# A change to a kernel

A Trainium2 kernel in raw Bass. Each change is traced through the code before it is run; then its result is given, and at the end why.

## The inputs

From the reference program:

~~~python
D_MODEL = 1024
BATCH = 1
SEQ = 512
DEPTH = 1
N_HEADS = 8
N_KV_HEADS = 2
HEAD_DIM = 64
GQA_GROUP = N_HEADS // N_KV_HEADS
ATTN_DIM = N_HEADS * HEAD_DIM
KV_DIM = N_KV_HEADS * HEAD_DIM
WINDOW = 128
ATTN_BLOCK = 128
ROT_DIM = HEAD_DIM // 4
ROPE_THETA = 500000.0
CONV_DIM = D_MODEL // 2
CONV_WIDTH = 3
SPLIT_SIZES = (ATTN_DIM, KV_DIM, KV_DIM, CONV_DIM, CONV_DIM, CONV_DIM, D_MODEL, D_MODEL)
PROJ_WIDTH = sum(SPLIT_SIZES)
SPLIT_POINTS = tuple(int(v) for v in np.cumsum(SPLIT_SIZES)[:-1])
N_GROUPS = 4
EXPERTS_PER_GROUP = 8
N_EXPERTS = N_GROUPS * EXPERTS_PER_GROUP
TOP_K = 2
D_FF_EXPERT = D_MODEL // 4
MOE_BLOCK = 128
NORM_EPS = 1e-6
MASK_VALUE = -1e30
DEPTH_2 = 2
GRID_W = 64
Q_BLOCK = 128
ROPE_THETA_2 = 10000.0
EPS = 1e-6
A_HEADS = 8
A_KV_HEADS = 2
B_HEADS = 8
B_Q_RANK = 384
B_KV_RANK = 256
B_NOPE = 64
B_ROPE = 32
B_V = 64
C_HEADS = 16
C_WIN_ROWS = 8
C_WIN_COLS = 16
D_FF = 4 * D_MODEL
A_Q = A_HEADS * HEAD_DIM
A_KV = A_KV_HEADS * HEAD_DIM
def setup_inputs(seed=0):
    out = dict(first_inputs(seed))
    for name, value in second_inputs(seed + 1).items():
        if name != "x":
            out[name + "_2"] = value
    return out
def setup_inputs(seed=0):
    import zlib
    import numpy as np
    out = dict(_drawn_inputs(seed))
    spreads = {}
    factors = {'q_norm_g': 7.567,
     'k_norm_g': 8.0,
     'attn_sink': 8.0,
     'b_router_group': 7.907,
     'b_router_expert': 5.142,
     'norm_mix_2': 4.155,
     'ev_a_q_norm_2': 8.0,
     'ev_a_k_norm_2': 8.0,
     'ev_b_q_norm_2': 8.0,
     'ev_b_kv_norm_2': 8.0,
     'od_rpb_2': 7.115}
    for name, (base, spread) in spreads.items():
        noise = np.random.default_rng([zlib.crc32(name.encode()), seed]).standard_normal(out[name].shape)
        drawn = base * np.exp(spread * noise) if base else spread * noise
        out[name] = __import__('jax').numpy.asarray(drawn.astype(out[name].dtype))
    for name, factor in factors.items():
        out[name] = (out[name] * factor).astype(out[name].dtype)
    return out
~~~

## The kernel

This version passes the check below. Parts that the changes do not touch are left out, as marked.

~~~python
from contextlib import ExitStack
import numpy as np
import concourse.bass as bass
from concourse import mybir
F = mybir.dt.float32
R = mybir.dt.float32r
I32 = mybir.dt.int32
U32 = mybir.dt.uint32
ALU = mybir.AluOpType
ACT = mybir.ActivationFunctionType
AX = mybir.AxisListType.X
T = 512
D = 1024
KB = 1024
BASE = 16512
EPS = 1e-6
NEG = -1e30
CAP = 64
NE = 32
NP = NE // 2
IN1, CONV, GATE, OUT1 = 0, 6, 18, 50
IN2, LOWC, ROT, UQ, UK, UV, EVO = 58, 64, 69, 70, 78, 82, 83
FFN0, QKV, ODO, FFN1, END = 91, 155, 179, 187, 251
KBS = [(0, 2), (0, 3), (1, 4), (2, 4)]
PACKED = [(0, 0), (0, 128), (2, 0), (3, 128)]
# ... lines 26 to 32 stand in the diff
    if n > 0:
        e.wait_ge(sem, n)
class Steps:
    def __init__(self, sem):
        self.sem, self.n = sem, 0
    def add(self, instruction):
# ... lines 39 to 49 stand in the diff
    def scores(self, s):
        return 2 * (s % self.sets)
    def columns(self, kb):
        qs = [b for b in range(4) if self.kbs[b][0] <= kb < self.kbs[b][1]]
        return qs[0] * 128, (qs[-1] + 1) * 128
def program(nc, A):
    ctx = ExitStack()
    with ctx:
        def sem(name):
            return ctx.enter_context(nc.semaphore(name))
        def at(name, shape, dt, kb):
            return nc.alloc_sbuf_tensor_at(name, shape, dt, offset=BASE + int(kb * KB))
        banks = ctx.enter_context(nc.psum_tensor("bank", [128, 8, 512], F))
        bank = [banks[:, i, :] for i in range(8)]
        X = at("X", [128, 8, T], F, 0)
        H = [at(f"H{i}", [128, 2, 8, T], R, 16 + 32 * i) for i in range(2)]
        raw = [at(f"raw{i}", [128, 1024], F, 80 + 4 * i) for i in range(6)]
        whi = [at(f"whi{i}", [128, 1024], R, k) for i, k in enumerate((104, 112, 116))]
        wlo = [at(f"wlo{i}", [128, 1024], R, k) for i, k in enumerate((108, 120, 124))]
        ident = at("ident", [128, 128], F, 128)
        ones = at("ones", [128, 128], F, 128.5)
        bones = at("bones", [128, 128], F, 129)
        permF = at("permF", [128, 128], F, 129.5)
        permA = at("permA", [128, 128], F, 130)
        permB = at("permB", [128, 128], F, 130.5)
        triu = at("triu", [128, 128], F, 131)
        vec = at("vec", [128, 128], F, 131.5)
        st = [at(f"st{i}", [128, 16], F, 132 + i / 16) for i in range(4)]
# ... lines 78 to 106 left out
        PbF = [at(f"PbF{i}", [128, 384], F, k) for i, k in enumerate((138, 139.5, 141, 142.5, 156, 157.5))]
# ... lines 108 to 111 left out
        GU = [at(f"GU{i}", [128, 8, 512], F, k) for i, k in enumerate((64, 144, 16, 32, 80, 176, 112))]
        DN = [at(f"DN{i}", [128, 2, 1024], F, k) for i, k in enumerate((48, 56, 96, 104, 192, 168))]
# ... lines 114 to 117 left out
        hb = [at(f"hb{i}", [128, D], F, k) for i, k in enumerate((140, 164))]
        hT = at("hT", [128, 8, 128], F, 160)
        yb = [at(f"yb{i}", [128, D], F, k) for i, k in enumerate((136, 200))]
# ... lines 121 to 135 left out
        L = small("L", 4, 36)
        best = {n: [small(n + c, 4, 1 if c in "mi" else w) for c in ("m", "d", "x", "i", "o")]
                for n, w in (("g", 4), ("u", 8), ("v", 8))}
        gd, gs, pg = small("gd", 4, 4), small("gs", 4, 1), small("pg", 4, 1)
        ei4, ein, e2, osum = small("ei4", 4, 4, 8), small("ein", 4, 8), small("e2", 4, 8), small("osum", 4, 8)
        dd, ex = small("dd", 4, 1), small("ex", 4, 1)
        AK, AS = small("AK", 2, 4, 32), small("AS", 4, 32)
        tmp, rr, ok = small("tmp", 2, 4, 32), small("rr", 2, 4), small("ok", 2, 4)
        dn, gt, gk, gov = small("dn", 4, 1), small("gt", 2, 4), small("gk", 2, 4), small("gov", 2, 4)
        flag = small("flag", 8)
        ropeA = at("ropeA", [128, 2, T], F, 156)
        ropeB = [at("ropeB0", [128, T], F, 160), at("ropeB1", [128, T], F, 204)]
        turnQ = [at(f"turnQ{i}", [128, T], F, 156 + 2 * i) for i in range(2)]
        qA = at("qA", [128, 4, T], F, 144)
        kA = at("kA", [128, T], F, 152)
        vA = at("vA", [128, 4, 128], F, 154)
        CH = at("CH", [128, 2, 5, T], R, 182)
        KR = at("KR", [128, T], F, 202)
        ZA = [[at(f"w{n}{i}", [128, T], F, k + 2 * i) for i in range(2)] for n, k in (("z", 162), ("s", 166), ("n", 170))]
        facc = [at(f"facc{i}", [128, T], F, 76 + 2 * i) for i in range(2)]
        r2 = at("r2", [128, T], F, 74)
        fq = [at(f"fq{i}", [128, T], F, 178 + 2 * i) for i in range(2)]
        PTA = [[at("PTA0", [128, 4, T], F, 162), at("PTA1", [128, 4, T], F, 170)],
               [at("PTA2", [128, 4, T], F, 26), at("PTA3", [128, 4, T], F, 34)]]
        PbA = [at(f"PbA{i}", [128, T], F, k) for i, k in enumerate((56, 58, 60, 62, 72, 138))]
        qB = [at(f"qB{i}", [128, T], F, k) for i, k in enumerate((16, 18, 20, 22, 24, 42, 44, 46))]
        kB = at("kB", [128, 8, T], F, 162)
# ... lines 163 to 169 stand in the diff
        kC = at("kC", [128, 8, T], F, 160)
        vC = at("vC", [128, 4, D], F, 176)
        rb8 = at("rb8", [128, T], F, 196)
# ... lines 173 to 185 stand in the diff
        def col(name, i=0):
            c = VEC[name] + i
            return vec[:, c:c + 1]
        def turned(h, PT, b):
            lo, hi = h.kbs[b]
            if h is hF:
                r, c = PACKED[b]
                return PT[:, r:r + hi - lo, c:c + 128]
            return PT[:, lo:hi, b * 128:(b + 1) * 128]
        def turned_keys(h, PT, kb):
            q0, q1 = h.columns(kb)
            if h is hF:
                n = (0, 256, 640, 1024)[kb]
                return PT[:, :, :].rearrange("p r c -> p (r c)")[:, n:n + q1 - q0]
            return PT[:, kb, q0:q1]
        def gate_bank(c):
            return 2 if c == GATE else (0, 1, 6, 3, 4, 5, 2, 7)[(c - 19) % 8]
        def late_bank(c):
            return (c - IN2) % 4 if c < LOWC + 3 else 4 if c == UK + 3 else (2, 3, 6)[(c - 67) % 3]
        def conv_bank(c):
            return c % 4 if c < CONV + 3 else (2, 3, 6)[c % 3]
        def by_row(ap):
            return ap.rearrange("p (r b c) -> p r b c", b=4, c=16)
        def blocked(ap):
            return ap.rearrange("p (b r c) -> p r b c", b=4, c=16)
        attn_hi, attn_lo = (lambda i: H1[:, i, :]), (lambda i: H1[:, 4 + i, :])
        conv_hi, conv_lo = (lambda i: H1[:, 8 + i, :]), (lambda i: H1[:, 12 + i, :])
# ... lines 213 to 221 left out
        s_hi, s_lo, s_tile, s_free = sem("split_hi"), sem("split_lo"), sem("tile_done"), sem("bank_freed")
# ... lines 223 to 226 left out
        s_vt, s_vnat = sem("v_turned"), sem("v_natural")
        s_score, s_mx, s_ng, s_ex, s_es = sem("scores"), sem("row_max"), sem("sink_less_max"), sem("exps"), sem("sink_exp")
        s_rs, s_nm, s_tr, s_ptv, s_pta = sem("row_scale"), sem("probs"), sem("probs_turned"), sem("pt_even"), sem("pt_odd")
        s_pv, s_oh, s_ol = sem("values"), sem("out_hi"), sem("out_lo")
# ... lines 231 to 252 left out
        def product(e, c, n, tiles):
            e.wait_ge(s_lo, c + 1)
            count = len(tiles)
            for k, (hi, lo) in enumerate(tiles):
                last = three(e, bank[n][:, :], c, k, 128, hi, lo, k == 0, k == count - 1)
            last.then_inc(s_tile, 1)
        def products(e, cs, ns, tiles, k0, k1, ready, n0):
            for k in range(k0, k1):
                e.wait_ge(ready, n0 + k + 1)
                hi, lo = tiles[k]
                for c, n in zip(cs, ns):
                    if k == 0:
                        e.wait_ge(s_lo, c + 1)
                    last = three(e, bank[n][:, :], c, k, 128, hi, lo, k == 0, k == 7)
                    if k == 7:
                        last.then_inc(s_tile, 1)
# ... lines 269 to 289 left out
            after(e, s_sin, g - 1)
            e.matmul(bank[6 + i % 2][:, :], perm[:, :], m[:, :], start=True, stop=True).then_inc(s_perm, 1)
        def heads_tensor(e, h, q, k, v, v_ready, ready, PT, Pb):
            def values(pi, part):
                out = bank[h.out_banks[pi % len(h.out_banks)]]
                g = h.pair0 + pi
                if 0 in part:
                    e.wait_ge(s_ptv, (h.unit0 + 8 * pi + 8) // 2)
                    e.wait_ge(s_pta, (h.unit0 + 8 * pi + 8) // 2)
                    if pi >= len(h.out_banks):
                        e.wait_ge(s_ol, g - len(h.out_banks) + 1)
                    v_ready(pi)
                for kb in part:
                    q0, q1 = h.columns(kb)
                    for hd in range(2):
                        last = e.matmul(out[64 * hd:64 * hd + 64, q0:q1], v(pi, kb, hd), turned_keys(h, PT[pi % 2][hd], kb),
                                        start=kb == 0, stop=kb == 3, skip_group_check=h.kbs is KBS)
                if 3 in part:
                    last.then_inc(s_pv, 1)
            for t in range(h.end):
                if t < h.n:
                    pi, b = h.step(t)
                    lo, hi = h.kbs[b]
                    for hd in range(2):
                        if t >= h.sets:
                            e.wait_ge(s_mx if h.mask else s_ex, h.unit0 + 2 * (t - h.sets) + hd + 1)
                        ready(pi, hd, b)
# ... lines 317 to 328 stand in the diff
                        for j in range(hi - lo):
                            last = e.transpose(out[:, j * 128:(j + 1) * 128], pb[:, j * 128:(j + 1) * 128], ident[:, :])
                        last.then_inc(s_tr, 1)
                    if pi:
                        values(pi - 1, (b,))
            yield h.end
            values(h.pairs - 1, range(4))
        def n_tiles(Hn):
            return [(Hn[:, 0, i, :], Hn[:, 1, i, :]) for i in range(8)]
        def tensor_front(e):
            n1 = n_tiles(H[0])
            products(e, (0, 1), (0, 1), n1, 0, 8, s_hlo, 0)
            product(e, 2, 2, n1)
            e.wait_ge(s_const, 176)
            square_sum(e, 0)
            for i in range(5):
                after(e, s_free, i)
                product(e, 3 + i, (3 + i) % 4, n1)
                if i >= 1:
                    if i == 2:
                        e.wait_ge(s_rbc, 1)
                    rotate_mm(e, i - 1, i - 1, permF, ZF[2][(i - 1) % 2])
                head_sum(e, i, i, ZF[1][i % 2])
            e.wait_ge(s_free, 5)
            product(e, 8, conv_bank(8), n1)
            rotate_mm(e, 4, 4, permF, ZF[2][0])
            e.wait_ge(s_free, 7)
# ... lines 356 to 362 left out
            for t in heads_tensor(
                    e, hF, lambda pi, hd, b: qF[64 * hd:64 * hd + 64, pi, b * 128:(b + 1) * 128],
                    lambda pi, hd, lo, hi: kF[64 * hd:64 * hd + 64, lo * 128:hi * 128],
                    lambda pi, kb, hd: vF[:, kb, 64 * hd:64 * hd + 64], lambda pi: e.wait_ge(s_vnat, 1), ready, PTF, PbF):
                if t < hF.end:
# ... lines 368 to 376 left out
            for i in range(8):
                for j, tiles in enumerate((n1, n1, cv_tiles, at_tiles)):
# ... lines 379 to 383 left out
                    if c == GATE + 3:
                        e.wait_ge(s_ol, 4)
# ... lines 386 to 392 left out
            products(e, (50, 51), (0, 1), m_tiles, 0, 8, s_mlo, 0)
# ... lines 394 to 521 left out
        def tensor_back(e):
            n3 = n_tiles(H[0])
            e.wait_ge(s_comb, 3)
            products(e, (58, 59, 60), (0, 1, 2), n3, 0, 8, s_hlo, 8)
# ... lines 526 to 548 left out
            for t in heads_tensor(
                    e, hA, lambda pi, hd, b: qA[64 * hd:64 * hd + 64, pi, b * 128:(b + 1) * 128],
                    lambda pi, hd, lo, hi: kA[64 * hd:64 * hd + 64, lo * 128:hi * 128],
                    lambda pi, kb, hd: vA[:, kb, 64 * hd:64 * hd + 64], lambda pi: e.wait_ge(s_vnat, 2), ready_a, PTA, PbA):
# ... lines 553 to 566 left out
                if 7 <= t < hA.end:
# ... lines 568 to 574 left out
                if t == hA.end:
# ... lines 576 to 580 left out
                    last.then_inc(s_fc, 1)
                    e.wait_ge(s_ptv, 32)
                    product(e, UK + 3, late_bank(UK + 3), ckv)
            def ready_b(pi, hd, b):
                if b == hd == 0:
                    if pi == 0:
                        e.wait_ge(s_kc, 2)
                        e.wait_ge(s_fcol, 1)
                    e.wait_ge(s_free, UK + pi + 1)
                if pi == hd == 0 and b == 1:
                    e.wait_ge(s_free, UK + 3)
            for t in heads_tensor(
                    e, hB, lambda pi, hd, b: qB[2 * pi + hd][:, b * 128:(b + 1) * 128],
                    lambda pi, hd, lo, hi: kB[:, 2 * pi + hd, lo * 128:hi * 128],
                    lambda pi, kb, hd: vB[:, kb, 64 * (2 * pi + hd):64 * (2 * pi + hd) + 64],
                    lambda pi: e.wait_ge(s_vb, 4), ready_b, PTB, PbB):
                if t == 1:
                    e.wait_ge(s_lo, UV + 1)
                    for b, n in enumerate(UV_BANKS):
                        if n == 5:
                            e.wait_ge(s_ol, 8)
                        if n == 4:
                            e.wait_ge(s_free, UK + 4)
                        i = 0
                        for k in range(2):
                            hi, lo = (CH[:, a, 3 + k, b * 128:(b + 1) * 128] for a in range(2))
                            wh, wl = (w[UV % 3][:, k * 512:(k + 1) * 512] for w in (whi, wlo))
                            for x, w in ((hi, wh), (lo, wh), (hi, wl)):
# ... lines 609 to 621 stand in the diff
            ffn_tensor(e, FFN0, n4, 3)
            products(e, (QKV, QKV + 1), (0, 1), n5, 0, 8, s_hlo, 24)
            square_sum(e, 4)
            def value_tile(i):
                e.wait_ge(s_free, freed(QKV + 16 + i))
                after(e, s_vnat, i if i >= 2 else 0)
                turn_four(e, bank[4 + i % 2], lambda b: tm[i % 2][:, b * 128:(b + 1) * 128], ident[:, :]).then_inc(s_vt, 1)
            for i in range(2, 23):
                c = QKV + i
                e.wait_ge(s_free, freed(c - 4))
# ... lines 632 to 656 stand in the diff
            square_sum(e, 6)
        def project_tensor(e, c0, tiles, nxt, f0, n0):
            for i in range(2, 8):
                c = c0 + i
                if i == 2:
                    e.wait_ge(s_pta, 48 if c0 == EVO else 80)
                    e.wait_ge(s_ptv, 48 if c0 == EVO else 80)
                if i >= 4:
                    e.wait_ge(s_free, freed(c - 4))
                product(e, c, i % 4, tiles)
            e.wait_ge(s_free, freed(c0 + 5))
            products(e, (f0, f0 + 1), (0, 1), nxt, 0, 8, s_hlo, n0)
        def ffn_tensor(e, f0, tiles, j):
            e.wait_ge(s_rbc, j)
            square_sum(e, j)
            u_tiles = n_tiles(U)
            for q in range(4):
                for i in range(8):
                    c = f0 + 16 * q + i
                    if q == 0 and i < 2:
                        continue
                    e.wait_ge(s_free, freed(c - 4))
                    product(e, c, i % 4, tiles)
                g = (0 if f0 == FFN0 else 32) + 8 * q
                for i in range(8):
                    c = f0 + 16 * q + 8 + i
                    e.wait_ge(s_free, freed(c - 4))
                    if i == 0:
                        products(e, (c,), (0,), u_tiles, 0, 8, s_ulo, g)
# ... lines 686 to 698 left out
        def scale_hi(e, n, i, Hn, gname):
            e.activation(Hn[:, 0, i, :], X[:, i, :], ACT.Identity, bias=0.0, scale=col(gname, i)).then_inc(s_hhi, 1)
# ... lines 701 to 707 left out
        def root(e, j, n, fine):
            e.wait_ge(s_ssq, j + 1)
            own_act.add(e.activation(rbc[:, :], bank[n][:, :], ACT.Ln, bias=col("eps"), scale=1.0 / D))
            e.wait_ge(own_act.sem, own_act.n)
            e.activation(rbc[:, :], rbc[:, :], ACT.Exp, scale=-0.5).then_inc(s_rexp if fine else s_rbc, 1)
            if fine:
                e.wait_ge(s_rexp, 1 if j == 2 else 3)
                e.activation(acc[:, :], rbc[:, :], ACT.Square).then_inc(s_rexp, 1)
        def head_square(e, i, g, Z):
            e.activation(Z[1][i % 2][:, :], Z[0][i % 2][:, :], ACT.Square).then_inc(s_zsq, 1)
        def head_root(e, i, g, Z, fine):
            s = Z[1][i % 2]
            e.wait_ge(s_bones, g + 1)
            own_act.add(e.activation(s[:, :], bank[4 + i % 2][:, :], ACT.Ln, bias=col("eps"), scale=1.0 / 64))
            e.wait_ge(own_act.sem, own_act.n)
            e.activation(s[:, :], s[:, :], ACT.Exp, scale=-0.5).then_inc(s_hrt, 1)
            if fine:
                e.wait_ge(s_hrt, g + 1)
                e.activation(Z[2][i % 2][:, :], s[:, :], ACT.Square).then_inc(s_hrt2, 1)
        def heads_scalar(e, h, PT, Pb, hi_out, view=None):
            def out(pi):
                src = bank[h.out_banks[pi % len(h.out_banks)]][:, :]
                e.wait_ge(s_pv, h.pair0 + pi + 1)
                e.copy(hi_out(pi), view(src) if view else src).then_inc(s_oh, 1)
            for t in range(h.end):
                if t < h.n:
                    pi, b = h.step(t)
                    lo, hi = h.kbs[b]
# ... lines 736 to 745 stand in the diff
                    if h.sink:
# ... lines 747 to 753 stand in the diff
                    e.wait_ge(s_tr, h.unit0 + 2 * u + 2)
                    if pi >= 2:
                        e.wait_ge(s_pv, h.pair0 + pi - 1)
                    e.copy(turned(h, PT[pi % 2][1], b),
                           bank[TURN_BANKS[1]][:, 0:(hi - lo) * 128].rearrange("p (k q) -> p k q", q=128)
                           ).then_inc(s_pta, 1)
                    if b == 3 and pi:
                        out(pi - 1)
            yield h.end
            out(h.pairs - 1)
        def scalar_front(e):
            e.preload_act_table_set("natural_log_exp_and_others")
            e.wait_ge(s_vec, 16)
            for i in range(8):
                e.wait_ge(s_x[i], 16)
                scale_hi(e, 0, i, H[0], "g1")
                if i in (0, 3, 6):
                    split_hi(e, i // 3)
            for i in range(8):
                square(e, 0, i)
            split_hi(e, 4)
            root(e, 0, 7, False)
            for i in range(5):
                e.wait_ge(s_free, i + 1)
                head_square(e, i, i, ZF)
                split_hi(e, 5 + i)
                head_root(e, i, i, ZF, False)
            def conv_mid(i):
                e.wait_ge(s_u, i + 1)
                e.activation(cf[3 * (i % 2) + 2][:, :], upad[i % 2][:, 1:T + 1], ACT.Identity, bias=col("cvb", i),
                             scale=col("cv1", i)).then_inc(s_cv1, 1)
# ... lines 785 to 814 left out
            own_act.add(e.activation(rc, bank[4][:, 0:4], ACT.Ln, bias=col("eps"), scale=1.0 / D))
            e.wait_ge(own_act.sem, own_act.n)
            e.activation(rc, rc, ACT.Exp, scale=-0.5).then_inc(s_rbc, 1)
            e.wait_ge(s_rbc, 2)
            e.wait_ge(s_tile, OUT1 + 8)
            for n in range(8):
                b, hf = n // 2, n % 2
                e.wait_ge(s_rowt, n + 1)
                e.activation(rows[b][:, hf * 512:(hf + 1) * 512], bank[n % 4][:, :], ACT.Copy, bias=0.0,
                             scale=rc[:, b:b + 1]).then_inc(s_rows, 1)
# ... lines 825 to 831 left out
        def scalar_experts(e):
            e.preload_act_table_set("silu_and_others")
            for p in range(NP):
# ... lines 835 to 841 left out
                e.activation(yb[p % 2][:, 0:512], bank[5][:, :], ACT.Copy, bias=0.0,
                             scale=gslot[:, p:p + 1]).then_inc(s_ya, 1)
# ... lines 844 to 853 left out
        def scalar_back(e):
# ... lines 855 to 866 left out
            def factor_in(i):
                src = bank[late_bank(LOWC + i)][:, :]
                e.wait_ge(s_tile, LOWC + i + 1)
                e.activation(CH[:, 0, i, :], src, ACT.Identity, bias=0.0, scale=col("bg", i)).then_inc(s_ch, 1)
# ... lines 871 to 880 left out
            for t in heads_scalar(e, hA, PTA, PbA, lambda i: H[1][:, 0, i, :]):
# ... lines 882 to 887 left out
                if t == 5 or 8 <= t < hA.end:
                    split_hi(e, UQ + 2 if t == 5 else UQ - 5 + t)
                if t == 5:
                    for a, w in ((0, 384), (1, 256)):
                        e.wait_ge(s_fmean, a + 1)
                        own_act.add(e.activation(fq[a][:, :], facc[a][:, :], ACT.Ln, bias=col("eps"), scale=1.0 / w))
                        e.wait_ge(own_act.sem, own_act.n)
                        e.activation(fq[a][:, :], fq[a][:, :], ACT.Exp, scale=-0.5).then_inc(s_froot, 1)
                if t == hA.end:
                    for odd in range(2):
                        p0 = 0 if odd else 64
                        e.wait_ge(s_rope, 11)
                        e.wait_ge(s_pv, 7)
                        e.copy(kB[p0:p0 + 64, :, :].rearrange("p (h o) t -> p h o t", o=2)[:, :, odd, :],
                               KR[p0:p0 + 64, :].unsqueeze(1).to_broadcast([64, 4, T])).then_inc(s_kc, 1)
            for t in heads_scalar(e, hB, PTB, PbB, lambda i: H[1][:, 0, 4 + i, :]):
                if t == 1:
                    e.wait_ge(s_fcol, 1)
                    for b in range(4):
                        e.wait_ge(*((s_tile, UV + 1) if b == 3 else (s_uv, b + 1)))
                        e.activation(vB[:, b, :], bank[UV_BANKS[b]][:, :], ACT.Copy, bias=0.0,
                                     scale=fcol[:, b:b + 1]).then_inc(s_vb, 1)
                    split_hi(e, EVO + 1)
                if t == hB.end:
# ... lines 912 to 914 left out
            split_hi(e, QKV + 4)
            root(e, 4, 7, True)
            for i in range(2, 23):
                split_hi(e, QKV + i + 2)
            for t in heads_scalar(e, hC, PTC, PbC, lambda i: by_row(H[0][:, 0, i, :]), blocked):
                if t == 1:
                    split_hi(e, QKV + 25)
                if t == hC.end:
                    split_hi(e, ODO + 2)
            project_scalar(e, ODO, 5, H[1], "gf1")
            ffn_scalar(e, FFN1, 5, None, None)
            root(e, 6, 7, False)
        def project_scalar(e, c0, j, Hn, gname):
            for i in range(8):
                split_hi(e, c0 + max(i + 2, 4))
                e.wait_ge(s_free, freed(c0 + i))
                if i == 0 and c0 == ODO:
# ... lines 932 to 937 left out
        def ffn_scalar(e, f0, j, Hn, gname):
            root(e, j, 7, False)
            for q in range(4):
                for i in range(8):
                    c = f0 + 16 * q + i
                    split_hi(e, max(c + 2, f0 + 4))
                    n = freed(c)
# ... lines 945 to 953 left out
                for i in range(8):
                    c = f0 + 16 * q + 8 + i
                    split_hi(e, c + 2)
                    if q == 3:
                        e.wait_ge(s_free, freed(c))
# ... lines 959 to 996 left out
                e.wait_ge(s_hrt2, g - 4)
                own(e, newton(e, bank[4 + i % 2], 64, m, s, s))
            else:
                e.wait_ge(s_hrt, g + 1)
            e.scalar_tensor_tensor(m[:, :], z[:, :], col(gname), s[:, :], ALU.mult, ALU.mult).then_inc(s_qn, 1)
        def rotate(e, i, g, sin, z, s, out):
            e.wait_ge(s_perm, g + 1)
            e.tensor_tensor(s[:, :], bank[6 + i % 2][:, :], sin, ALU.mult).then_inc(s_sin, 1)
            e.wait_ge(s_cos, g + 1)
            e.wait_ge(s_sin, g + 1)
            e.tensor_tensor(out, z[:, :], s[:, :], ALU.add).then_inc(s_rope, 1)
        def natural(e, n, g, out, w=128):
            e.wait_ge(s_vt, g + 1)
            e.tensor_copy(out, bank[n][:, 0:4 * w].rearrange("p (a b) -> p a b", b=w)).then_inc(s_vnat, 1)
        def heads_vector(e, h, PT, Pb, mask, mask_ready, lo_out, hi_in, view=None):
            def out(pi):
                src = bank[h.out_banks[pi % len(h.out_banks)]][:, :]
                e.wait_ge(s_oh, h.pair0 + pi + 1)
                e.tensor_tensor(lo_out(pi), view(src) if view else src, hi_in(pi).bitcast(F),
                                ALU.subtract).then_inc(s_ol, 1)
            for t in range(h.end):
                if t < h.n:
                    pi, b = h.step(t)
                    lo, hi = h.kbs[b]
                    nk = (hi - lo) * 128
                    s = st[t % 4]
                    if t >= 4:
# ... lines 1024 to 1033 stand in the diff
                                                   scalar=first, op0=ALU.add, op1=ALU.min,
                                                   accum_out=s[:, hd:hd + 1]).then_inc(s_mx, 1)
                    else:
                        e.wait_ge(s_score, h.unit0 + 2 * t + 2)
                        e.tensor_reduce(s[:, 0:2], banks[:, h.scores(t):h.scores(t) + 2, :], AX, ALU.max,
                                        negate=True).then_inc(s_mx, 2)
                    if h.sink:
                        e.wait_ge(s_mx, h.unit0 + 2 * t + 2)
                        e.tensor_tensor(s[:, 6:8], s[:, 0:2],
                                        nsink[:, :].rearrange("p (a b) -> p a b", b=4)[:, :, pi], ALU.subtract
                                        ).then_inc(s_ng, 1)
                yield t
                if 1 <= t <= h.n:
                    s = st[(t - 1) % 4]
                    e.wait_ge(s_ex, h.unit0 + 2 * t)
                    if h.sink:
# ... lines 1050 to 1056 stand in the diff
                    e.wait_ge(s_tr, h.unit0 + 2 * u + 1)
                    if pi >= 2:
                        e.wait_ge(s_pv, h.pair0 + pi - 1)
                    e.tensor_copy(turned(h, PT[pi % 2][0], b),
                                  bank[TURN_BANKS[0]][:, 0:(hi - lo) * 128].rearrange("p (k q) -> p k q", q=128)
                                  ).then_inc(s_ptv, 1)
                    if b == 3 and pi:
                        out(pi - 1)
            yield h.end
            out(h.pairs - 1)
        def residual(e, c, n):
            e.wait_ge(s_tile, c + 1)
            after(e, s_free, freed(c) - 1)
            i = n[1]
            e.tensor_tensor(X[:, i, :], X[:, i, :], bank[n[0]][:, :], ALU.add).then_inc(s_free, 1)
        def vector_front(e):
            e.wait_ge(s_vec, 16)
            own(e, e.tensor_scalar(nsink[:, :], vec[:, VEC["sink"]:VEC["sink"] + 8], -1.0, None, ALU.mult))
            own(e, e.tensor_scalar(col("akg"), col("akg"), 0.125, None, ALU.mult))
            for i in range(8):
                scale_lo(e, 0, i, H[0], "g1")
                if i in (0, 3, 6):
                    split_lo(e, i // 3)
            for i in range(8):
                add_square(e, 0, i)
            split_lo(e, 4)
            e.wait_ge(s_rbc, 1)
# ... lines 1084 to 1124 left out
            for t in heads_vector(e, hF, PTF, PbF, lambda hd, b: maskF[:, 128 if b == 0 else 0:256 if b == 3 else 384],
# ... lines 1126 to 1137 left out
                if t == hF.end:
# ... lines 1139 to 1318 left out
        def vector_back(e):
# ... lines 1320 to 1362 left out
            for t in heads_vector(e, hA, PTA, PbA, None, None, lambda i: H[1][:, 1, i, :], lambda i: H[1][:, 0, i, :]):
# ... lines 1364 to 1401 left out
                    c = UQ + t - 9
                    e.wait_ge(s_tile, c + 1)
                    e.tensor_tensor(qB[t - 9][:, :], bank[late_bank(c)][:, :], turnQ[(t - 9) % 2][:, :],
                                    ALU.mult).then_inc(s_free, 1)
                if 10 <= t < 15:
                    factor_root(1, t - 10)
                if t == hA.end:
                    e.wait_ge(s_fc, 1)
                    e.tensor_copy(fcol, bank[1][:, 0:4]).then_inc(s_fcol, 1)
                    e.wait_ge(s_pv, 7)
                    e.wait_ge(s_frdy, 2)
                    for i in range(4):
                        e.wait_ge(s_tile, UK + i + 1)
                        for odd in range(2):
                            p0 = 64 * odd
                            last = e.tensor_tensor(kB[p0:p0 + 64, 2 * i + odd, :], bank[late_bank(UK + i)][p0:p0 + 64, :],
                                                   fq[1][p0:p0 + 64, :], ALU.mult)
                        last.then_inc(s_free, 1)
            for t in heads_vector(e, hB, PTB, PbB, None, None, lambda i: H[1][:, 1, 4 + i, :], lambda i: H[1][:, 0, 4 + i, :]):
                if t == 1:
                    split_lo(e, EVO + 1)
                if t == hB.end:
                    split_lo(e, EVO + 2)
            project_vector(e, EVO, 3, H[0], "gf0", 16)
            ffn_vector(e, FFN0, 3, H[1], "gm1", 24)
            split_lo(e, QKV + 4)
            fine_root(e, 2, 7)
# ... lines 1429 to 1461 stand in the diff
            ffn_vector(e, FFN1, 5, None, None, 0)
            e.wait_ge(s_rbc, 7)
            for i in range(8):
                e.wait_ge(s_free, freed(END - 8 + i))
                e.scalar_tensor_tensor(X[:, i, :], X[:, i, :], col("gfin", i), rbc[:, :], ALU.mult,
                                       ALU.mult).then_inc(s_fin, 1)
        def project_vector(e, c0, j, Hn, gname, n):
            for i in range(8):
                split_lo(e, c0 + max(i + 2, 4))
                residual(e, c0 + i, (i % 4, i))
                scale_lo(e, n, i, Hn, gname)
                add_square(e, j, i)
            split_lo(e, c0 + 12)
        def ffn_vector(e, f0, j, Hn, gname, n):
            e.wait_ge(s_rbc, j + 1)
            for q in range(4):
                for i in range(8):
                    c = f0 + 16 * q + i
                    g = (0 if f0 == FFN0 else 32) + 8 * q + i
                    split_lo(e, max(c + 2, f0 + 4))
                    a, b = fu[2 * (i % 2)], fu[2 * (i % 2) + 1]
                    e.wait_ge(s_tile, c + 1)
                    after(e, s_usq, g - 1)
                    e.scalar_tensor_tensor(a[:, :], bank[i % 4][:, :], 0.0, rbc[:, :], ALU.max, ALU.mult).then_inc(s_free, 1)
                    e.wait_ge(s_uhi, g + 1)
                    e.tensor_tensor(U[:, 1, i, :], b[:, :], U[:, 0, i, :].bitcast(F), ALU.subtract).then_inc(s_ulo, 1)
                for i in range(8):
                    c = f0 + 16 * q + 8 + i
                    split_lo(e, c + 2)
                    residual(e, c, (i % 4, i))
                    if q == 3:
                        if Hn is not None:
                            scale_lo(e, n, i, Hn, gname)
                        add_square(e, j + 1, i)
        def rotate_cos(e, i, g, cos, m, z):
            e.wait_ge(s_qn if g < 10 else s_free, g + 1 if g < 10 else ROT + 1)
            e.tensor_tensor(z[:, :], m[:, :], cos, ALU.mult).then_inc(s_cos, 1)
        def heads_pool(e, h, Pb):
            for t in range(h.n):
                lo, hi = h.kbs[h.step(t)[1]]
# ... lines 1502 to 1508 stand in the diff
        def gpsimd_front(e):
            e.memset(zero[:, :], 0.0).then_inc(s_zset, 1)
            e.wait_ge(s_tab, 32)
            for i in range(5):
                rotate_cos(e, i, i, ropeF[:, 0, :], ZF[2][i % 2], ZF[0][i % 2])
            for t in heads_pool(e, hF, PbF):
                pass
            e.wait_ge(s_acc, 14)
            e.memset(hb[0][:, :], 0.0).then_inc(s_zset, 1)
            e.wait_ge(s_zset, 2)
            e.wait_ge(s_hrow, 64)
            e.wait_ge(s_idx, 2)
            gather(e, 0)
            e.memset(hb[1][:, :], 0.0).then_inc(s_zset, 1)
            e.wait_ge(s_zset, 3)
            gather(e, 1)
        def gather(e, p):
            e.indirect_dma_start(
                out=hb[p % 2][:, :], out_offset=None, in_=A["hrow"],
                in_offset=bass.IndirectOffsetOnAxis(ap=idx[:, 0, p:p + 1], axis=0), bounds_check=T - 1,
                oob_is_err=False).then_inc(s_hb[p % 2], 16)
        def gpsimd_experts(e):
            e.wait_ge(s_zero, 128)
            for p in range(NP):
                if p + 2 < NP:
                    e.wait_ge(s_ht, 2 * p + 2)
                    gather(e, p + 2)
# ... lines 1536 to 1545 left out
        def gpsimd_back(e):
# ... lines 1547 to 1553 left out
            for h, Pb in ((hB, PbB), (hC, PbC)):
                for t in heads_pool(e, h, Pb):
# ... lines 1556 to 1662 left out
        def sync_back(e):
# ... lines 1664 to 1670 left out
            load(e, QKV + 28)
            e.wait_ge(s_free, freed(QKV + 7))
# ... lines 1673 to 1675 left out
            load(e, QKV + 31)
# ... lines 1677 to 1717 left out
VECS = [("eps", 1), ("g1", 8), ("g2", 8), ("gm0", 8), ("gf0", 8), ("gm1", 8), ("gf1", 8), ("gfin", 8),
        ("qg", 1), ("kg", 1), ("aqg", 1), ("akg", 1), ("sink", 8), ("cv0", 4), ("cv1", 4),
        ("cv2", 4), ("cvb", 4), ("bg", 5)]
def tables():
# ... lines 1722 to 1734 left out
    def perm(pairs, size=128):
        m = np.zeros((128, 128), f)
        for a, b_ in pairs:
# ... lines 1738 to 1764 left out
    pb = [x for p in range(4) for x in axial(32 * p, 16)]
    c["c_permB"] = perm([x[:2] for x in pb])
    c["c_ropeB"] = table(128, pb)
    turn = np.ones((2, 128, T), f)
    for i, p in enumerate((64, 0)):
# ... lines 1770 to 1776 left out
def layout(v):
# ... lines 1778 to 1851 left out
    cols["sink"] = np.broadcast_to(arr("attn_sink")[0][:, None], (8, 128))
# ... lines 1853 to 1879 left out
~~~

## The check

Each version is built for the chip and then run in the instruction-level simulator with its race detector on. The run must end, and the outputs must be finite and agree with the reference within bounds. A version can fail by a data race, a semaphore race, a deadlock, NaN or inf, wrong values, a read of memory that it has not written, or a refusal by the build. The simulator fills memory that was never written with NaN and refuses most reads of bytes that still belong to an earlier tile.

## Change 1, to the kernel above

~~~diff
--- before.py
+++ after.py
@@ -26,7 +26,6 @@
 FULL = [(0, 4)] * 4
 TURN_BANKS = (4, 7)
 UV_BANKS = (7, 6, 5, 4)
-LAG = 2
 def freed(c):
     return c + 1 if c < UV else c
 def after(e, sem, n):
@@ -39,11 +38,11 @@
         self.n += 1
         instruction.then_inc(self.sem, 1)
 class Heads:
-    def __init__(self, pairs, unit0, pair0, kbs, scale, out_banks, sink=False, mask=None, sets=2):
+    def __init__(self, pairs, unit0, pair0, kbs, scale, out_banks, sink=False, mask=None, sets=2, lag=2):
         self.pairs, self.unit0, self.pair0, self.kbs, self.sets = pairs, unit0, pair0, kbs, sets
         self.scale, self.out_banks, self.sink, self.mask = scale, out_banks, sink, mask
         self.n = 4 * pairs
-        self.end = self.n + LAG
+        self.lag, self.end = lag, self.n + lag
         self.step0 = unit0 // 2
     def step(self, s):
         return s // 4, s % 4
@@ -163,7 +162,7 @@
         vB = at("vB", [128, 4, T], F, 144)
         PTB = [[at("PTB0", [128, 4, T], F, 26), at("PTB1", [128, 4, T], F, 34)],
                [at("PTB2", [128, 4, T], F, 188), at("PTB3", [128, 4, T], F, 196)]]
-        PbB = [at(f"PbB{i}", [128, T], F, k) for i, k in enumerate((178, 180, 182, 184, 186, 204))]
+        PbB = [at(f"PbB{i}", [128, T], F, k) for i, k in enumerate((178, 180, 182, 184, 186, 204, 152, 154))]
         U = at("U", [128, 2, 8, T], R, 144)
         fu = [at(f"fu{i}", [128, T], F, 176 + 2 * i) for i in range(4)]
         qC = at("qC", [128, 8, T], F, 144)
@@ -173,13 +172,13 @@
         bia = [at(f"bia{i}", [128, 896], F, 192 + 3.5 * i) for i in range(2)]
         PTC = [[at("PTC0", [128, 4, T], F, 48), at("PTC1", [128, 4, T], F, 56)],
                [at("PTC2", [128, 4, T], F, 64), at("PTC3", [128, 4, T], F, 72)]]
-        PbC = [at(f"PbC{i}", [128, 384], F, k) for i, k in enumerate((199.25, 200.75, 202.25, 203.75, 205.25, 138))]
+        PbC = [at(f"PbC{i}", [128, 384], F, k) for i, k in enumerate((199.25, 200.75, 202.25, 203.75, 205.25, 138, 139.5, 141))]
         BO = [(0, 256), (256, 640), (256, 640), (640, 896)]
         hF = Heads(4, 0, 0, KBS, 0.125, (5,), sink=True, mask=True, sets=1)
         hA = Heads(4, 32, 4, FULL, 1.0, (5,), sets=1)
-        hB = Heads(4, 64, 8, FULL, 1.0, (5, 6))
+        hB = Heads(4, 64, 8, FULL, 1.0, (5, 6), lag=3)
         scale_b = float(np.float32(96.0) ** np.float32(-0.5))
-        hC = Heads(8, 96, 12, KBS, 1.0, (5, 6), mask=True)
+        hC = Heads(8, 96, 12, KBS, 1.0, (5, 6), mask=True, lag=3)
         VEC = {}
         for n, (name, w) in enumerate(VECS):
             VEC[name] = sum(k for _, k in VECS[:n])
@@ -317,12 +316,12 @@
                         e.matmul(bank[h.scores(t) + hd][:, 0:(hi - lo) * 128], q(pi, hd, b), k(pi, hd, lo, hi),
                                  start=True, stop=True).then_inc(s_score, 1)
                 yield t
-                u = t - LAG
+                u = t - h.lag
                 if u >= 0:
                     pi, b = h.step(u)
                     lo, hi = h.kbs[b]
                     for hd in range(2):
-                        out, pb = bank[TURN_BANKS[hd]], Pb[(2 * u + hd) % 6]
+                        out, pb = bank[TURN_BANKS[hd]], Pb[(2 * u + hd) % len(Pb)]
                         e.wait_ge(s_nm, h.unit0 + 2 * u + hd + 1)
                         if u:
                             e.wait_ge(s_pta if hd else s_ptv, h.step0 + u)
@@ -609,13 +608,13 @@
                                 last = e.matmul(bank[n][:, :], x, w, start=i == 0, stop=i == 5)
                                 i += 1
                         last.then_inc(s_tile if b == 3 else s_uv, 1)
-                if t == LAG:
+                if t == hB.lag:
                     e.wait_ge(s_vb, 4)
                 if t == hB.end:
                     e.wait_ge(s_ex, 96)
                     mix = n_tiles(H[1])
-                    products(e, (83, 84), (0, 1), mix, 0, 7, s_ol, 4)
-            products(e, (83, 84), (0, 1), mix, 7, 8, s_ol, 4)
+                    products(e, (83, 84), (0, 1), mix, 0, 3, s_ol, 4)
+            products(e, (83, 84), (0, 1), mix, 3, 8, s_ol, 4)
             n4 = n_tiles(H[0])
             project_tensor(e, EVO, mix, n4, FFN0, 16)
             n5 = n_tiles(H[1])
@@ -632,25 +631,27 @@
                 product(e, c, i % 4, n5)
                 if i >= 17:
                     value_tile(i - 17)
-            value_tile(6)
             def ready_c(pi, hd, b):
-                if pi == hd == b == 0:
-                    e.wait_ge(s_free, freed(QKV + 22))
+                if pi == hd == 0 and b < 2:
+                    e.wait_ge(s_free, freed(QKV + 21 + b))
             for t in heads_tensor(
                     e, hC, lambda pi, hd, b: qC[64 * hd:64 * hd + 64, pi, b * 128:(b + 1) * 128],
                     lambda pi, hd, lo, hi: kC[64 * hd:64 * hd + 64, pi, lo * 128:hi * 128],
                     lambda pi, kb, hd: vC[:, kb, 128 * pi + 64 * hd:128 * pi + 64 * hd + 64],
                     lambda pi: e.wait_ge(s_vnat, 2 + pi + 1), ready_c, PTC, PbC):
+                if t == 0:
+                    value_tile(6)
                 if t == 1:
                     e.wait_ge(s_rbc, 5)
                     product(e, QKV + 23, 7, n5)
+                if t == 3:
                     value_tile(7)
-                    e.wait_ge(s_vnat, 10)
+                    e.wait_ge(s_vnat, 9)
                 if t == hC.end:
                     e.wait_ge(s_mx, 160)
                     odd = n_tiles(H[0])
-                    products(e, (ODO, ODO + 1), (0, 1), odd, 0, 7, s_ol, 12)
-            products(e, (ODO, ODO + 1), (0, 1), odd, 7, 8, s_ol, 12)
+                    products(e, (ODO, ODO + 1), (0, 1), odd, 0, 3, s_ol, 12)
+            products(e, (ODO, ODO + 1), (0, 1), odd, 3, 8, s_ol, 12)
             n6 = n_tiles(H[1])
             project_tensor(e, ODO, odd, n6, FFN1, 32)
             ffn_tensor(e, FFN1, n6, 5)
@@ -736,10 +737,10 @@
                     nk = (hi - lo) * 128
                     s = st[t % 4]
                     for hd in range(2):
-                        pb = Pb[(2 * t + hd) % 6]
+                        pb = Pb[(2 * t + hd) % len(Pb)]
                         e.wait_ge(s_mx, h.unit0 + 2 * t + hd + 1)
-                        if t >= 3 and not h.mask:
-                            e.wait_ge(s_tr, h.unit0 + 2 * t + hd - 5)
+                        if 2 * t >= len(Pb) and not h.mask:
+                            e.wait_ge(s_tr, h.unit0 + 2 * t + hd + 1 - len(Pb))
                         src = pb if h.mask else bank[h.scores(t) + hd]
                         e.activation(pb[:, 0:nk], src[:, 0:nk], ACT.Exp, bias=s[:, hd:hd + 1],
                                      scale=-1.0 if h.mask else 1.0, accum_out=s[:, 2 + hd:3 + hd]).then_inc(s_ex, 1)
@@ -747,7 +748,7 @@
                         e.wait_ge(s_ng, t + 1)
                         e.activation(s[:, 6:8], s[:, 6:8], ACT.Exp).then_inc(s_es, 1)
                 yield t
-                u = t - LAG
+                u = t - h.lag
                 if u >= 0:
                     pi, b = h.step(u)
                     lo, hi = h.kbs[b]
@@ -1024,10 +1025,10 @@
                         e.wait_ge(s_nm, h.unit0 + 2 * t - 6)
                     if h.mask:
                         for hd in range(2):
-                            pb, scores = Pb[(2 * t + hd) % 6], bank[h.scores(t) + hd]
+                            pb, scores = Pb[(2 * t + hd) % len(Pb)], bank[h.scores(t) + hd]
                             e.wait_ge(s_score, h.unit0 + 2 * t + hd + 1)
-                            if t >= 3:
-                                e.wait_ge(s_tr, h.unit0 + 2 * t + hd - 5)
+                            if 2 * t >= len(Pb):
+                                e.wait_ge(s_tr, h.unit0 + 2 * t + hd + 1 - len(Pb))
                             mask_ready(pi, hd, b)
                             first = nsink[:, pi + 4 * hd:pi + 4 * hd + 1] if h.sink else 3e38
                             e.tensor_tensor_reduce(out=pb[:, 0:nk], in0=scores[:, 0:nk], in1=mask(hd, b), scale=-h.scale,
@@ -1050,7 +1051,7 @@
                         e.wait_ge(s_es, t)
                         own(e, e.tensor_tensor(s[:, 2:4], s[:, 2:4], s[:, 6:8], ALU.add))
                     e.reciprocal(s[:, 4:6], s[:, 2:4]).then_inc(s_rs, 1)
-                u = t - LAG
+                u = t - h.lag
                 if u >= 0:
                     pi, b = h.step(u)
                     lo, hi = h.kbs[b]
@@ -1429,33 +1430,40 @@
             e.wait_ge(s_rbc, 5)
             e.wait_ge(s_tile, QKV)
             own(e, e.tensor_scalar(rb8[:, :], rbc[:, :], 0.125, None, ALU.mult))
-            def value_in(i):
+            def value_take(i):
                 e.wait_ge(s_tile, QKV + 16 + i + 1)
                 after(e, s_vnat, i + 1 if i >= 2 else 0)
                 n = 7 if i == 7 else i % 4
                 e.tensor_tensor(blocked(tm[i % 2][:, :]), by_row(bank[n][:, :]), by_row(rbc[:, :]),
                                 ALU.mult).then_inc(s_free, 1)
+            def value_natural(i):
                 natural(e, 4 + i % 2, 2 + i, vC[:, :, 128 * i:128 * i + 128])
             for i in range(23):
                 c = QKV + i
                 if i >= 2:
                     split_lo(e, c + 2)
                 if i >= 17:
-                    value_in(i - 17)
+                    value_take(i - 17)
+                    value_natural(i - 17)
                 if i < 16:
                     dst = (qC if i < 8 else kC)[:, i % 8, :]
                     e.wait_ge(s_tile, c + 1)
                     e.tensor_tensor(blocked(dst), by_row(bank[i % 4][:, :]), by_row((rb8 if i < 8 else rbc)[:, :]),
                                     ALU.mult).then_inc(s_free, 1)
-            value_in(6)
             def bias_ready(pi, hd, b):
                 if b != 2:
                     e.wait_ge(s_bia[hd][(b + 1) // 2], 16 * (pi + 1))
             for t in heads_vector(e, hC, PTC, PbC, lambda hd, b: bia[hd][:, BO[b][0]:BO[b][1]], bias_ready,
                                   lambda i: by_row(H[0][:, 1, i, :]), lambda i: by_row(H[0][:, 0, i, :]), blocked):
+                if t == 0:
+                    value_take(6)
                 if t == 1:
+                    value_natural(6)
                     split_lo(e, QKV + 25)
-                    value_in(7)
+                if t == 2:
+                    value_take(7)
+                if t == 4:
+                    value_natural(7)
                 if t == hC.end:
                     split_lo(e, ODO + 2)
             project_vector(e, ODO, 5, H[1], "gf1", 32)
@@ -1502,7 +1510,7 @@
                 nk = (hi - lo) * 128
                 e.wait_ge(s_rs, h.step0 + t + 1)
                 for hd in range(2):
-                    pb = Pb[(2 * t + hd) % 6]
+                    pb = Pb[(2 * t + hd) % len(Pb)]
                     e.tensor_scalar(pb[:, 0:nk], pb[:, 0:nk], st[t % 4][:, 4 + hd:5 + hd], 1.0, ALU.mult,
                                     ALU.mult).then_inc(s_nm, 1)
                 yield t
~~~

### Trace

**Step 1. Inventory, in diff order.**
- `LAG` goes. `Heads` takes `lag=2` and sets `self.end = n + lag`.
- `PbB` gains 2 KiB slots at 152 and 154. `PbC` gains 1.5 KiB slots at 139.5 and 141.
- `hB` and `hC` get `lag=3`; hF and hA keep 2.
- Tensor: `u = t - h.lag`, slots `% len(Pb)`.
- hB: the `s_vb` wait moves to t=3, and the EVO products split at k=3 instead of 7.
- hC tensor: `ready_c` waits per b. `value_tile(6)` moves to t=0 and `value_tile(7)` to t=3, with `s_vnat` 9 instead of 10. The ODO products split at 3.
- Scalar: slot wait on `s_tr` is `unit0+2t+hd+1-len(Pb)` when `2t >= len(Pb)`. The vector mask path changes likewise.
- Vector: `value_in` becomes `value_take` and `value_natural`, placed at t=0,1 and t=2,4. Pool: modulus only.

**Step 2. Does the slot formula protect eight slots and still give the old waits for six?** With six, t=3, hd=0 gives unit0+6+1-6 = unit0+1, and the old form gave unit0+6-5 = unit0+1. hF and hA are unchanged. With eight, t=4, hd=0 reuses slot 0 and waits unit0+1, the hd=0 transpose of step 0. At t=15 (hB), hd=1 uses slot 7 and waits 64+24=88, which is step 11 hd 1, the previous user of slot 7. Exact at both ends.

**Step 3. Can lag 3 deadlock?** Tensor at t issues scores(t), gated by step t-2, and then transposes step t-3. Vector or scalar at t needs transposes of step t-4, issued by Tensor at t-1. Transposing step t-3 needs `s_nm` for t-3, which needs `s_rs` from vector iteration t-2. It also needs `s_ptv` for t-4, copied in vector iteration t-1. Every requirement points to an earlier iteration. At hC t=4, vector waits `s_nm` 98, so both halves of step 0 are scaled; their `s_rs` came at t=1. The last transpose is at t=n+2, and `range(h.end)` reaches it. No cycle.

**Step 4. Are PbB 152 and 154 free?** vB is 4·512·4 = 8 KiB at 144 and ends at 152. Slots 6 and 7 cover 152..156 and fall on kA (152..154) and vA (154..156); turnQ starts at 156. The first write is the exp of hB step 3, which no longer has an `s_tr` wait. It waits `s_mx` 71 or 72. Vector gave that after `s_score` 72, posted by matmuls behind hA's last `values`, which read vA. The TensorE page says matmuls complete in program order. kA was read earlier still. The later U (144) write follows FFN0 tiles, issued after all hB transposes. Closed by `e.wait_ge(s_mx, ...)`.

**Step 5. hB's `s_vb` wait.** UV writes banks 7,6,5,4 at t=1, and scalar evacuates them at t=1. The first transposes into banks 4 and 7 are now at t=3, after the yield, and the wait at `t == hB.lag` sits in front of them. The first `values` is at t=7. The order holds.

**Step 6. Product splits.** hB: k=0..2 waits `s_ol` 5..7, already given by hA. `values(3)` is then issued to bank 6, and k=3..7 waits 8..12. `last.then_inc` at k=7 remains in the second call, and start and stop remain k=0 and k=7. Banks 0 and 1 do not meet banks 5 and 6. hC: `s_ol` 13..15, then 16..20; pairs 0..2 have long been out. `s_mx` 160 = 96+64. This changes the issue order only.

**Step 7. Score banks in hC.** scores(0) uses banks 0 and 1; QKV+20 and QKV+21 (i=20,21) used them. The wait for b=0 is `freed(QKV+21)`, covering both. scores(1) uses banks 2 and 3; QKV+22 is in bank 2, and the b=1 wait is `freed(QKV+22)`. Bank 3's QKV+19 is older. Vector issues mask(0) before `value_take(6)`, and mask(0) needs scores(0) and its bias load, neither of which waits for take 6. No loop.

**Step 8. Value tiles 6 and 7.** natural(i) brings `s_vnat` to i+3.
- Tile 6: Tensor t=0 waits for the free of QKV+22. `value_take(6)` itself waited `s_vnat` 7, which is natural(4), so bank 4 and tm[0] are reusable. natural(6) at vector t=1 waits `s_vt` 9, and `s_vnat` becomes 9.
- Tile 7: the product goes to bank 7 at Tensor t=1. take(7) at vector t=2 waits `s_vnat` 8, which is natural(5), and frees bank 7. Tensor t=3 turns tm[1] into bank 5, then waits `s_vnat` 9. Only then do transposes enter banks 4 and 7. Bank 4 was read by natural(6), covered by 9; bank 7 was read by take(7), covered by the free wait in `value_tile(7)`.

**Step 9. Dropping 10 to 9 leaves natural(7)'s read of bank 5 without a direct wait. Who orders the first `values(0)` into bank 5?** That is at Tensor t=7 (u=4), waiting `s_ptv` 52. The 52nd increment is vector's copy for u=3 at t=6, issued after natural(7) at t=4. The PSUM page gives VectorE's queue as strict FIFO, and these ops drain one after another. The same-engine warning concerns a read of freshly written data; here a read precedes an unrelated later completion. vC's last columns are waited by `s_vnat` 10 at pi=7. The order is real, though indirect.

**Step 10. PTC0 at 48 overlays n5.** QKV+23 reads n5 at Tensor t=1; PTC0 is first written after `s_tr` at t=3, later than before. Fine. In `split_lo(QKV+25)`, weight slot c%3 was last used by QKV+22, already consumed.

**Step 11. PbC 139.5..142.5.** First written by mask step 3 at vector t=3, with no `s_tr` wait. At that time tm[1] still awaits `value_tile(7)`. The addresses of tm, rbc, acc and the square tiles are in omitted lines, so an overlap cannot be tested. Of the shown tensors, PbF, hb[0] and yb[0] touch that range, all from earlier phases. qC starts at 144 and PbC slot 5 ends at 139.5. Nothing printed collides.

**Step 12. Remaining names.** Printed uses of `LAG`, `% 6` and `value_in` are all replaced; omitted lines cannot be checked. The engines and operand kinds of the ops are unchanged. st[t%4]: scaling of step t-4 is waited before reuse, and lag does not touch it.

**Step 13. Weighing.** No printed line gives a fault. The riskiest new access is the bank 5 write after natural(7), closed by `e.wait_ge(s_ptv, (h.unit0 + 8 * pi + 8) // 2)` with VectorE's order. Next is the unseen placement of tm against the new PbC slots, which could race if it overlapped. The forecast is a pass.

Verdict before the run: it passes the check (chance of passing: 75 in 100).

### Result

The version passed the check. It also gave the right result on a Trainium2 chip.

## Why change 1 passed

A near version deadlocked:

~~~text
DeadlockException: Deadlock detected!
simulate(): machine quiescent with 33 timeline(s) still parked — deadlock:
  core 0 I-13112: parked on SemWait { wait: SyncWait { sync_type: semaphore, id: 145, ant_name: Some("bank_freed"), wait_mode: sem_ge_imm, wait_value: Some(177), wait_reg: None }, receive_overhead_ns: 29 }
  core 0 I-16564: parked on SemWait { wait: SyncWait { sync_type: semaphore, id: 166, ant_name: Some("row_max"), wait_mode: sem_ge_imm, wait_value: Some(97), wait_reg: None }, receive_overhead_ns: 8 }
[cut]
~~~

From that version to this one:

~~~diff
--- before.py
+++ after.py
@@ -633,6 +633,6 @@
                     value_tile(i - 17)
             def ready_c(pi, hd, b):
-                if pi == hd == b == 0:
-                    e.wait_ge(s_free, freed(QKV + 22))
+                if pi == hd == 0 and b < 2:
+                    e.wait_ge(s_free, freed(QKV + 21 + b))
             for t in heads_tensor(
                     e, hC, lambda pi, hd, b: qC[64 * hd:64 * hd + 64, pi, b * 128:(b + 1) * 128],
~~~

The place most easily broken is the start of `hC`. Vector's mask step for t=0 stands before the yield and waits `s_score` 97; only after it comes `value_take(6)`, whose `then_inc(s_free, 1)` brings `bank_freed` to freed(QKV+22) = 177.

The near version made Tensor wait for 177 before scores(0). Tensor needed the take, the take stood behind Vector's mask step, and that step needed Tensor's first score. The message fits: one timeline is parked on `bank_freed` 177 (I-13112) and one on `row_max` 97 (I-16564), which is Scalar's first exp wait, 96+0+0+1. Vector's own parked wait is not in the printed part, so `s_score` 97 is likely.

The passing line, `e.wait_ge(s_free, freed(QKV + 21 + b))`, asks for 176 at b=0. `value_take(5)` gave that before the loop, and it covers banks 0 and 1 (QKV+20, QKV+21), which scores(0) writes. The wait for 177 moves to b=1, where scores(1) writes bank 2, last filled by QKV+22; Vector issues that take before mask step 1. The deciding rule comes from the code: a wait must not need an increment that another engine gives only after a step which that same wait holds back. In the older kernel `value_in(6)` stood before the loop, so waiting for 177 was harmless.

The trace in hindsight. The forecast was right. Step 7 decided it: it paired b=0 with freed(QKV+21), b=1 with freed(QKV+22), and saw that mask(0) precedes `value_take(6)`.

Step 3 is false in "Every requirement points to an earlier iteration." Vector's mask at t waits `h.unit0 + 2 * t + hd + 1` on `s_score`, from Tensor's same t, and its copy waits `s_tr` for u = t-3, also from Tensor's same t. The same-iteration link on `s_score` closes the near version's cycle.

Step 11's list of shown tensors in 139.5..142.5 is incomplete: `PbA[5]`, 2 KiB at 138, reaches 140 and so touches the new slot at 139.5. It belongs to hA, an earlier phase, so the step's conclusion for the printed tensors stands.

Steps 11 and 12 rested on left-out lines: the place of `tm` against `PbC` at 139.5 and 141, and unseen uses of old names. The pass settles that these did no harm in the simulator run.

To carry over. When an operation that frees a bank is moved behind an engine's first step of a software pipeline, check that the other engine's wait before that first step does not ask for the moved increment.
